# A change to a kernel

A Trainium2 kernel in raw Bass. Each change is traced through the code before it is run; then its result is given, and at the end why.

## The inputs

From the reference program:

~~~python
D_MODEL = 2048
BATCH = 1
SEQ = 256
DEPTH = 1
MEM_LEN = 256
MIX_W = D_MODEL
LRU_W = MIX_W // 4
LRU_BLOCKS = 4
LRU_CONV = 4
LRU_C = 8.0
ML_W = 3 * MIX_W // 8
ML_HEADS = 4
ML_DH = ML_W // ML_HEADS
ML_QKV_BLOCK = 4
ML_CONV = 4
ML_CHUNK = 128
MO_W = MIX_W - LRU_W - ML_W
MO_HEADS = 6
MO_DH = MO_W // MO_HEADS
MOBA_BLOCK = 256
MOBA_TOPK = 3
MOBA_Q_CHUNK = 16
XA_HEADS = 4
XA_DH = 128
XA_W = XA_HEADS * XA_DH
RMS_EPS = 1e-6
LN_EPS = 1e-5
NEG_INF = -1e30
SPLIT_SIZES = (LRU_W, LRU_W, ML_W, ML_W, ML_W, ML_HEADS, ML_HEADS, MO_W, MO_W, MO_W, MO_W)
IN_COLS = sum(SPLIT_SIZES)
SPLIT_POINTS = tuple(int(v) for v in np.cumsum(SPLIT_SIZES)[:-1])
DEPTH_2 = 2
GRID_W = 64
CTX_LEN = 256
N_MIXERS = 2
N_POOL_LAYERS = (DEPTH_2 + N_MIXERS - 1) // N_MIXERS
N_MLA_LAYERS = DEPTH_2 // N_MIXERS
POOL_WIDTH = D_MODEL
POOL_GROUPS = 4
POOL_GROUP_DIM = POOL_WIDTH // POOL_GROUPS
POOL_WINDOWS = (2, 4, 8, 16)
MLA_HEADS = 16
Q_LORA_RANK = 512
KV_LORA_RANK = 512
Q_BLOCK = 128
def setup_inputs(seed=0):
    out = dict(first_inputs(seed))
    for name, value in second_inputs(seed + 1).items():
        if name != "x":
            out[name + "_2"] = value
    return out
def setup_inputs(seed=0):
    import zlib
    import numpy as np
    out = dict(_drawn_inputs(seed))
    spreads = {}
    factors = {'mix_norm_g': 2.87,
     'lru_ba': 8.0,
     'lru_bx': 8.0,
     'ml_conv_b': 5.031,
     'ml_bi': 64.0,
     'ml_norm_g': 7.864,
     'xa_norm_g': 8.0,
     'mem_norm_g': 8.0,
     'ada_b_2': 3.274,
     'pool_b_grp_2': 8.0,
     'mla_q_norm_2': 3.429}
    for name, (base, spread) in spreads.items():
        noise = np.random.default_rng([zlib.crc32(name.encode()), seed]).standard_normal(out[name].shape)
        drawn = base * np.exp(spread * noise) if base else spread * noise
        out[name] = jnp.asarray(drawn.astype(out[name].dtype))
    for name, factor in factors.items():
        out[name] = (out[name] * factor).astype(out[name].dtype)
    return out
~~~

## The kernel

This version passes the check below. Parts that the changes do not touch are left out, as marked.

~~~python
from contextlib import ExitStack
import numpy as np
import concourse.bass as bass
from concourse import mybir
F32 = mybir.dt.float32
F32R = mybir.dt.float32r
ACT = mybir.ActivationFunctionType
ALU = mybir.AluOpType
AX = mybir.AxisListType
P = 128
T = 256
D = 2048
KD = D // P
GW = 512
KC = 4
# ... lines 16 to 28 left out
        self.width = width or tiles * P
        self.pack = pack
        self.half = half
        self.src = src
        self.dest = dest
        self.col0 = col0
        self.korder = korder or list(range(chunks))
# ... lines 36 to 41 left out
def plan(steps):
# ... lines 43 to 45 left out
    last = {}
    for p in steps:
        p.chunk0, p.tile0 = chunk, tile
# ... lines 49 to 54 left out
        if p.banks != banks:
            turn, banks = 0, p.banks
        if p.first is not None:
            turn = p.first
        for i in range(p.groups):
            for n in range(p.tiles):
                if p.banks == 2:
                    bank = 2 * (i % 2) + n // 2
                    count[p.freed[n]] += 1
                    p.bank[i, n], p.bank_wait[i, n] = bank, None if n % 2 else last.get(bank)
# ... lines 65 to 70 left out
                p.bank[i, n], p.bank_wait[i, n] = bank, last.get(bank)
# ... lines 72 to 106 left out
XAK, XAV = 32, 36
CT0 = 16
YT0 = 32
KT, KTOK = 67, 73
MIXED = [16 + n for n in range(16)] + [67, 68, 69, 70, 48, 49, 50, 51]
# ... lines 112 to 114 left out
class Steps:
    def __init__(self, sem, order):
        self.sem, self.order, self.done = sem, {key: n + 1 for n, key in enumerate(order)}, 0
        self.chain = None
    def inc(self, ins, *key):
        self.done += 1
        assert self.order[key] == self.done, (key, self.order[key], self.done)
        ins.then_inc(self.sem, 1)
        if self.chain:
            self.chain.wait_ge(self.sem, self.done)
    def wait(self, eng, *key):
        eng.wait_ge(self.sem, self.order[key])
def build(nc, a, out):
# ... lines 128 to 131 left out
    kv = Product("kv", wkv, 4, 2, 4, 1, "root1", half=1, dest=XAK, banks=5, by_token=(1,))
    win_a = Product("win_a", w_in, 4, 6, 4, 1, "root1", dest=LX, by_token=(4,))
    win_b = Product("win_b", w_in, 4, 1, 3, 1, "root1", dest=LX + 24, col0=6 * GW)
    win_c = Product("win_c", w_in, 4, 6, 4, 1, "root1", dest=MIXED, col0=3336, banks=4, by_token=(3,))
# ... lines 136 to 138 left out
    xo = Product("xo", wo, 1, 4, 4, 1, "add1", src="ps", dest=0, banks=6, first=1)
# ... lines 140 to 144 left out
    kr = Product("kr", mw_in, 1, 1, 1, 2, "copy2", dest=("kr", 0), col0=2 * GW, width=64, pack="twice", banks=6)
# ... lines 146 to 157 left out
    products = [kv, win_a, win_b, win_c, mixa, mixo, xq, xo] + pool_chain + [cq, mg01, mg2, ckv, kr, mg3]
# ... lines 159 to 163 left out
    def chunk_of(p, i, j):
        return p.chunk0 + (MO_ORDER.index((i, j)) if p is mo else p.chunks * i + j)
    ada = {win_a: 1, po: 2}
# ... lines 167 to 173 stand in the diff
              xq: {(0, 1): 2, (0, 3): 2}, xo: {(0, 0): 4},
              pu[3]: {(0, 2): 1, (0, 3): 1}, pu[0]: {(0, 0): 1, (0, 1): 1, (0, 2): 2, (0, 3): 2}}
    STRIP0, STRIP1, FIRST_ROWS = 24, 76, 64
    SPARSE[po] = {(i, j): 2 if (i, j) < (3, 2) else 0 for i in range(4) for j in range(4)}
    UNITS, unit = {}, 0
    for p in products:
        for key in [(p.name, i, j) for i in range(p.groups) for j in range(p.chunks)]:
            n = SPARSE[p].get(key[1:], 0) if p in SPARSE else ada.get(p, 0)
            UNITS[key] = list(range(unit, unit + n))
# ... lines 183 to 187 left out
    with ctx:
        def sb(name, shape, dt=F32):
            return ctx.enter_context(nc.sbuf_tensor(name, shape, dt))
        def sem(name):
            return ctx.enter_context(nc.semaphore(name))
        all_steps = []
        def steps(name, order):
            st = Steps(sem(name), order)
            all_steps.append((name, st))
            return st
        BIG = sb("big", [P, NB, T])
        BIGR = nc.alloc_sbuf_tensor_at("big_rounded", [P, NB, T], F32R, offset=nc.sbuf_base - NB * T * 4)
        XS_AT = nc.sbuf_base
        XS = sb("operand", [P, KD, 2, 2 * T], F32R)
        PS_AT = nc.sbuf_base
        PS = sb("operand_small", [P, KC, 2, 2 * T], F32R)
        XSF = nc.alloc_sbuf_tensor_at("scratch", [P, KD, 2, 2 * T], F32, offset=XS_AT)
        PSF = nc.alloc_sbuf_tensor_at("scratch_small", [P, KC, 2, 2 * T], F32, offset=PS_AT)
        RAW = sb("raw", [P, 2, KC, GW])
# ... lines 207 to 212 left out
        PV = sb("vectors", [P, 3 * P])
# ... lines 214 to 217 left out
        ident = sb("ident", [P, P])
        ones = sb("ones", [P, P])
        RST = sb("rstd", [P, T])
        small = sb("small", [P, 64])
# ... lines 222 to 228 left out
        raw_ready = [[sem(f"raw_ready{n}{h}") for h in range(2)] for n in range(2)]
        hi_ready, lo_ready, chunk_done, tile_done = sem("hi_ready"), sem("lo_ready"), sem("chunk_done"), sem("tile_done")
        dve_freed, act_freed = sem("bank_freed_dve"), sem("bank_freed_act")
        gate_ready, resid = sem("gate_ready"), sem("residual_step")
        heads_high = sem("heads_high")
        ada_loaded = [sem("ada_loaded0"), sem("ada_loaded1")]
        late_loaded = [sem(f"late_loaded{n}") for n in range(2)]
        ada_summed, rows_moved, rows_turned = sem("ada_summed"), sem("ada_rows_moved"), sem("ada_rows_turned")
        gate_rows_in = sem("gate_rows_in")
        ada_link = sem("ada_link")
        strips_done, strip_columns = sem("ada_strips_done"), sem("strip_columns")
        freed = {"dve": dve_freed, "act": act_freed}
        ident_in, blocks_in, mask_in, vec_in = [sem(n + "_in") for n in ("ident", "blockmask", "mlmask", "vectors")]
        mem_in, x_in, ctx_in = [[sem(f"{n}_in{q}") for q in range(4)] for n in ("mem", "x", "ctx")]
        ctx_rows_in = [sem(f"ctx_rows_in{h}") for h in range(2)]
        hf_ready, xh_ready, xs_ready = sem("normed"), sem("operand_high"), sem("operand_ready")
        out_done, md = sem("out_done"), sem("modulation_step")
        tile = lambda t: BIG[:, t, :]
        def spare(n):
            return XSF[:, n // 2, n % 2, T:2 * T]
        SMALL = PSF[:, :, :, :].rearrange("p k a t -> p (k a t)")
        blockmask, mlmask = spare(19)[:, 0:P], spare(19)[:, P:2 * P]
# ... lines 251 to 269 stand in the diff
            u -= max(0, min(u, STRIP1) - STRIP0)
            return 4 * u if u <= 160 - (STRIP1 - STRIP0) else 640 - 4 * (STRIP1 - STRIP0) + 2 * (u - 160 + STRIP1 - STRIP0)
# ... lines 272 to 301 left out
        def act_high(act, p, i, j):
            c = chunk_of(p, i, j)
            slot = c % 2
            for h in range(2):
                act.wait_ge(raw_ready[slot][h], 16 * (c // 2 + 1))
                if c >= 2:
                    act.wait_ge(chunk_done, 2 * (c - 2) + h + 1)
# ... lines 309 to 312 left out
        def dve_low(dve, p, i, j, parts=(0, 1)):
            c = chunk_of(p, i, j)
            slot = c % 2
            for h in parts:
# ... lines 317 to 321 left out
                ins.then_inc(lo_ready, 1)
        def wait_tile(eng, p, i, n):
            if i in p.by_token:
                n |= 1
            if n < p.tiles - 1:
                eng.wait_ge(tile_done, p.tile0 + n + 1 + (p.tiles - 1) * i)
            else:
                eng.wait_ge(chunk_done, 2 * (chunk_of(p, i, p.chunks - 1) + 1))
# ... lines 330 to 349 left out
        def act_evac(act, p, i, only=None):
            for n in range(p.tiles) if only is None else [only]:
# ... lines 352 to 354 left out
                elif p.kind == "copy2":
# ... lines 356 to 358 left out
                    if p.dest[0] == "pool_u":
                        if p.dest[1] < 3:
                            act.wait_ge(split_lo, splits[f"pp{p.dest[1] + 1}"] + n + 1)
# ... lines 362 to 397 left out
                elif p.kind == "gate2":
                    wait_tile(act, p, i, n)
                    if p is pgate[2]:
                        act.wait_ge(split_lo, splits["pp0"] + 4)
# ... lines 402 to 410 left out
        def dve_evac(dve, p, i, only=None):
            for n in range(p.tiles) if only is None else [only]:
# ... lines 413 to 442 left out
                elif p.kind == "root1":
                    wait_tile(dve, p, i, n)
                    nc.vector.tensor_tensor(d, PB[p.bank[i, n]][:, 0:T], RM if p is kv else RST[:, :], ALU.mult).then_inc(dve_freed, 1)
# ... lines 446 to 559 left out
        def pe_block(pe, p, i, j, n, k):
            slot = (p.chunk0 + p.chunks * i + j) % 2
            bank = PB[p.bank[i, n]]
            kk = p.korder[j] * KC + k
            hi, lo = HI[:, slot, k, n * P:(n + 1) * P], LO[:, slot, k, n * P:(n + 1) * P]
            first, last = j == 0 and k == 0, j == p.chunks - 1 and k == KC - 1
            if p.seqs == 1:
                x, out_ = (XS if p.src == "xs" else PS)[:, kk, :, p.half * T:(p.half + 1) * T], own_half(p, bank, n)
                first = first and not (p.banks == 2 and n % 2)
            elif p.src == "mixed":
                x, out_ = PS[:, kk - 12] if kk >= 12 else XS[:, kk], bank[:, :]
            else:
                x, out_ = (XS if p.src == "xs" else PS)[:, kk], bank[:, :]
            if p is cq:
                x, out_ = XS[:, kk, :, 0:T + 2], bank[:, 0:T + 2]
            if p.two_sums:
                pe.matmul(bank[:, :].rearrange("p (s t) -> p s t", s=2), hi, x, start=first, stop=False, skip_group_check=True)
            else:
                pe.matmul(out_, hi, x[:, 0, :], start=first, stop=False, skip_group_check=True)
                pe.matmul(out_, hi, x[:, 1, :], start=False, stop=False, skip_group_check=True)
            return pe.matmul(out_, lo, x[:, 0, :], start=False, stop=last, skip_group_check=True)
        def pe_bank(pe, p, i, n):
            if p.bank_wait[i, n]:
                pe.wait_ge(freed[p.bank_wait[i, n][0]], p.bank_wait[i, n][1])
# ... lines 584 to 599 left out
        def pe_chunk(pe, p, i, j, slab=None, between=None):
            c = p.chunk0 + p.chunks * i + j
            for h in range(2):
# ... lines 603 to 606 left out
                for n in range(p.tiles):
# ... lines 608 to 613 left out
                    elif h == 1 and j == p.chunks - 1:
                        ins.then_inc(tile_done, 1)
# ... lines 616 to 619 left out
        def pe_rope_keys(pe):
            slot, bank = kr.chunk0 % 2, PB[kr.bank[0, 0]][:, :]
            pe_bank(pe, kr, 0, 0)
            for h in range(2):
                pe.wait_ge(lo_ready, 2 * kr.chunk0 + h + 1)
# ... lines 625 to 629 left out
                ins.then_inc(chunk_done, 1)
        def pe_modulation(pe, u):
            if in_strips(u):
                pe_strips(pe, u)
            else:
                pe_ada(pe, u // 8)
        def pe_half(pe, p, j, seq, tiles, last):
            c = p.chunk0 + j
            for h in range(2):
                pe.wait_ge(lo_ready, 2 * c + h + 1)
                for n in tiles:
                    if seq and h == 0 and j == 0:
                        pe_bank(pe, p, 0, n)
                    for k in (2 * h, 2 * h + 1):
                        slot, kk = c % 2, p.korder[j] * KC + k
                        hi, lo = HI[:, slot, k, n * P:(n + 1) * P], LO[:, slot, k, n * P:(n + 1) * P]
                        x, out_ = XS[:, kk, :, seq * T:(seq + 1) * T], PB[p.bank[0, n]][:, seq * T:(seq + 1) * T]
# ... lines 647 to 649 left out
                if last and n == p.tiles - 1:
                    ins.then_inc(chunk_done, 1)
        def pe_tile(pe, p, n):
            if n == 0:
                pe.wait_ge(lo_ready, 2 * p.chunk0 + 1)
            pe_bank(pe, p, 0, n)
            for k in range(KC):
                if n == 0 and k == 2:
                    pe.wait_ge(lo_ready, 2 * p.chunk0 + 2)
                ins = pe_block(pe, p, 0, 0, n, k)
            if n == p.tiles - 1:
                ins.then_inc(chunk_done, 2)
            else:
                ins.then_inc(tile_done, 1)
        def pe_value_tile(pe, p, m):
            slot, n = p.chunk0 % 2, 2 * m + 1
            pe_bank(pe, p, 0, n)
            values = lambda buf, k: buf[:, slot, k, :].rearrange("p (n d) -> p n d", d=P)[:, 1:4:2, :]
            for t in range(2):
                tokens, out_ = slice(P * (2 * m + t), P * (2 * m + t + 1)), PB[p.bank[0, n]][:, T * t:T * t + T]
# ... lines 670 to 673 left out
            if m:
                ins.then_inc(chunk_done, 2)
            else:
                ins.then_inc(tile_done, 1)
# ... lines 678 to 743 left out
        def load_rows(eng, rows, src, h, loaded):
            eng.dma_start(rows[:, h], src[h * P:(h + 1) * P, :]).then_inc(loaded[h], 16)
        def row_squares(act, rows, h, sums, loaded):
            act.wait_ge(loaded[h], 16)
# ... lines 748 to 764 left out
        def dve_operand(dve, n, first, last):
            def low(k):
                dve.wait_ge(xh_ready, n["xh0"] + k + 1)
                hf, hi, lo = hf_tile(n, k), n["dst"](k, 0).bitcast(F32), n["dst"](k, 1)
                if n["shift"] is None:
                    nc.vector.tensor_sub(lo, hf, hi).then_inc(xs_ready, 1)
                else:
                    nc.vector.scalar_tensor_tensor(lo, hf, n["shift"](k), hi, ALU.add, ALU.subtract).then_inc(xs_ready, 1)
# ... lines 773 to 804 left out
        sc_act = sem("silu_c_sigmoid")
# ... lines 806 to 814 left out
        root_table = sem("root_table")
        front_act = steps("front_act_steps", [("h0", k) for k in range(4)] + [("hm", q) for q in range(1, 4)]
# ... lines 817 to 819 left out
        SQF = [BIG[:, 64:68, :], BIG[:, 68:72, :], BIG[:, 40:44, :], BIG[:, 44:48, :]]
        four_of = lambda t0, q: BIG[:, t0 + 4 * q:t0 + 4 * q + 4, :]
# ... lines 822 to 828 stand in the diff
                    if i == 0:
                        front_dve.wait(pe, "lm", j)
                    pe_chunk(pe, kv, i, j, slab_after(kv, i, j))
# ... lines 832 to 846 left out
                            ins = pe.matmul(PB[6][:, 0:T], ones[:, :], SQF[0][:, k, :], start=k == 0, stop=k == 3)
                        front_pe.inc(ins, "rx")
# ... lines 849 to 862 stand in the diff
                        front_act.inc(ins, "h0", k)
                if name != "h0":
                    front_act.inc(ins, name, q)
            def squares(t0, q, name):
                front_act.inc(s(SQF[q], four_of(t0, q), ACT.Square), name, q)
            memory_high = lambda q: channels_high(1, CT0, "mem_g", q, mem_in, "hm" if q else "h0")
# ... lines 869 to 874 stand in the diff
            memory_high(3)
            squares(CT0, 0, "sm")
            act_high(act, kv, 0, 2)
# ... lines 878 to 883 stand in the diff
            front_pe.wait(act, "rm")
            front_act.inc(s(RM, PB[5][:, 0:T], ACT.Sqrt, bias=EPS, scale=1.0 / D), "rm")
            for j in range(4):
                act_high(act, kv, 1, j)
# ... lines 888 to 915 left out
        def dve_front(dve):
            v, st = nc.vector, front_dve
            dve_setup(dve)
            dve.wait_ge(vec_in, 16)
            def channels_low(half, t0, gain, q, high, name):
                if high != "h0":
                    front_act.wait(dve, high, q)
                for k in range(4):
                    if high == "h0":
                        front_act.wait(dve, "h0", k)
# ... lines 926 to 934 left out
            memory_low = lambda q: channels_low(1, CT0, "mem_g", q, "hm" if q else "h0", "lm")
            x_low = lambda q: channels_low(0, 0, "mix_g", q, "hx", "lx")
            memory_low(0)
            dve_low(dve, kv, 0, 0)
            memory_low(1)
            dve_low(dve, kv, 0, 1)
            memory_low(2)
            memory_low(3)
            dve_low(dve, kv, 0, 2)
# ... lines 944 to 949 stand in the diff
            assert place["c"] == CCOL and place["c_ctx"] == CCOL + 16
            setup.wait(dve, "silu")
# ... lines 952 to 954 left out
            for j in range(4):
                dve_low(dve, kv, 1, j)
                if j == 0:
                    dve_evac(dve, kv, 0)
                x_low(j)
                if j == 2:
                    dve.wait_ge(ident_in, 16)
# ... lines 962 to 987 left out
            dve_low(dve, win_c, 0, 0)
            dve_evac(dve, win_b, 0)
            dve_strip_columns(dve)
# ... lines 991 to 1003 stand in the diff
                sp_chunk(sp, kv, 1, q)
            sp_product(sp, win_a)
            sp_product(sp, win_b)
        ends = {"pe": sem("stage_end_pe"), "act": sem("stage_end_act"), "dve": sem("stage_end_dve")}
# ... lines 1008 to 1012 left out
                if other != me:
                    eng.wait_ge(ends[other], stages[me])
# ... lines 1015 to 1020 stand in the diff
            st.inc(v.reciprocal(t, t), "rec")
            st.wait(dve, "rec")
            st.inc(v.tensor_tensor(z, y, t, ALU.mult), "z")
            st.wait(dve, "z")
# ... lines 1025 to 1036 stand in the diff
        MW = spare(18)[:, 0:72].rearrange("p (n t o) -> p n t o", n=3, t=6)
        mw_in = sem("ml_w_in")
        gb = small[:, 56:58]
        CCOL = 32
        sp4, spt, spz, spz2 = small[:, 0:4], small[:, 4:8], small[:, 8:12], small[:, 12:16]
        xc, ra, ix, lq = (lambda b, n=n: spare(n + b) for n in (0, 4, 8, 12))
        gb_in = sem("gate_bias_in")
# ... lines 1044 to 1072 left out
            lru_dve.inc(v.scalar_tensor_tensor(sp4, spz, 2.0, spt, ALU.mult, ALU.add), "sp")
# ... lines 1074 to 1120 left out
        split_hi, split_lo = sem("split_high"), sem("split_low")
        splits = {}
# ... lines 1123 to 1129 left out
        def dve_split(dve, name, k, src, dst, hi):
            dve.wait_ge(split_hi, splits[name] + k + 1)
            nc.vector.tensor_sub(dst, src, hi.bitcast(F32)).then_inc(split_lo, 1)
        def rows(n):
            return spare(n)[0:4, :]
        rF, rY, rT, rZ, rZ2, rB, rE, rM = (rows(n) for n in (26, 27, 22, 23, 24, 28, 29, 30))
# ... lines 1136 to 1143 left out
        fg_in, sel_in, lw_in = sem("forget_rows_in"), sem("sel_in"), sem("lru_w_in")
        mg_dve = steps("mg_dve", [("f",), ("i",)] + [(n,) for n in l1p_names()] + [("fm",), ("lf",), ("b0",), ("b1",),
# ... lines 1146 to 1149 left out
        def act_rates(act):
            s = nc.scalar.activation
            mg_dve.wait(act, "bm")
# ... lines 1153 to 1156 left out
        def act_weights(act, h):
            mg_dve.wait(act, "t", h)
# ... lines 1159 to 1189 left out
        def dve_weights(dve):
            v, st = nc.vector, mg_dve
            mg_pe.wait(dve, "cols")
# ... lines 1193 to 1200 left out
        def pe_mgates(pe):
            mg_act.wait(pe, "s1")
            mg_dve.wait(pe, "qe")
# ... lines 1204 to 1439 left out
        def act_beside(act, c):
# ... lines 1441 to 1470 left out
            elif c == 5:
                act_silu(act, 5)
                mg_dve.wait(act, "f")
# ... lines 1474 to 1511 left out
        def dve_beside(dve, c):
# ... lines 1513 to 1531 left out
            elif c == 5:
# ... lines 1533 to 1536 left out
                dve_low(dve, win_c, 1, 2)
                for n in range(3, 9):
                    dve_blocks(dve, n)
            elif c == 6:
                for n in range(9, 18):
# ... lines 1542 to 1549 stand in the diff
            elif c == 9:
                dve_maxima(dve)
            elif c == 10:
# ... lines 1553 to 1601 left out
        def pe_middle(pe):
# ... lines 1603 to 1606 left out
            pe.wait_ge(split_lo, splits["lru"] + 4)
# ... lines 1608 to 1653 left out
        dist_in = sem("distances_in")
        scale_o = float(P) ** -0.5
# ... lines 1656 to 1671 stand in the diff
        cr_out = lambda h: PB[5] if h % 2 == 0 else PB[xq.bank[0, 0]]
        cr_operand = lambda h, part: PS[:, h, part, 0:T]
        def pe_cross_scores(pe, h):
# ... lines 1675 to 1678 left out
            cr_pe.inc(ins, "s", h)
        def pe_cross(pe):
            def turn(h):
                cr_dve.wait(pe, "nr", h, 1)
                if h >= 2:
                    cr_act.wait(pe, "pt", h - 2)
                for kt in range(2):
                    for qt in range(2):
                        ins = pe.transpose(cr_turned(h)[:, kt * T + qt * P:kt * T + (qt + 1) * P],
                                           CL(h)[:, qt, kt * P:(kt + 1) * P], ident[:, :])
                cr_pe.inc(ins, "t", h)
            def output(h):
                cr_act.wait(pe, "pt", h)
                if h >= 2:
                    pe.wait_ge(split_lo, splits["xo"] + h - 1)
                for kt in range(2):
                    ins = pe.matmul(cr_out(h)[:, 0:T], cr_v(h)[:, kt * P:(kt + 1) * P], CP(h)[:, kt, :],
# ... lines 1696 to 1714 stand in the diff
            def turned(h):
                cr_pe.wait(act, "t", h)
                if h >= 2:
                    cr_pe.wait(act, "o", h - 2)
                cr_act.inc(s(CP(h).rearrange("p a t -> p (a t)"), cr_turned(h)[:, :], ACT.Copy), "pt", h)
            def high(h):
                cr_pe.wait(act, "o", h)
                act_split(act, "xo", h, cr_out(h)[:, 0:T], cr_operand(h, 0))
# ... lines 1723 to 1735 stand in the diff
        def dve_cross(dve):
            v, st = nc.vector, cr_dve
            def maxima(h):
                m = cr_stat(h)
                cr_pe.wait(dve, "s", h)
                st.inc(v.tensor_reduce(m[:, 0:2], cr_scores(h)[:, :].rearrange("p (q t) -> p q t", q=2), AX.X, ALU.max), "mx", h)
                st.inc(v.tensor_scalar(m[:, 0:2], m[:, 0:2], -scale_o, None, ALU.mult), "nm", h)
            def probs(h):
                m = cr_stat(h)
                cr_act.wait(dve, "e", h, 1)
                st.inc(v.reciprocal(m[:, 2:4], m[:, 2:4]), "rs", h)
                for qt in range(2):
                    st.inc(v.tensor_scalar(CL(h)[:, qt, :], CL(h)[:, qt, :], m[:, 2 + qt:3 + qt], None, ALU.mult), "nr", h, qt)
            def low(h):
                dve_split(dve, "xo", h, cr_out(h)[:, 0:T], cr_operand(h, 1), cr_operand(h, 0))
            dve_evac(dve, xq, 0, 0)
            dve_evac(dve, xq, 0, 1)
            maxima(0)
# ... lines 1754 to 1768 stand in the diff
        mb_zz = steps("moba_z_dve", [("z", h) for h in range(6)])
        mb_pe = steps("moba_pe", [("v",), ("s", 0), ("s", 1), ("t", 0), ("s", 2), ("t", 1), ("o", 0),
                                  ("s", 3), ("t", 2), ("o", 1), ("s", 4), ("t", 3), ("o", 2), ("s", 5), ("t", 4), ("o", 3),
                                  ("t", 5), ("o", 4), ("o", 5)])
        mb_act = steps("moba_act", [("v",), ("e", 0, 0), ("e", 0, 1), ("pt", 0)]
                       + [x for h in range(1, 6) for x in (("e", h, 0), ("e", h, 1), ("pt", h))])
        mb_dve = steps("moba_dve", [x for h in range(6) for x in
                                    [("l", h), ("mx", h), ("nm", h)] + ([("o", h - 2)] if h >= 2 else [])
# ... lines 1777 to 1781 left out
        def pe_moba(pe, c):
# ... lines 1783 to 1793 left out
            def turn_probs(h):
                mb_dve.wait(pe, "nr", h, 1)
                if h:
                    mb_act.wait(pe, "pt", h - 1)
# ... lines 1798 to 1802 left out
            def output(h):
                mb_act.wait(pe, "pt", h)
                if h:
                    mb_dve.wait(pe, "o", h - 1)
                else:
                    mb_act.wait(pe, "v")
                for kt in range(2):
                    ins = pe.matmul(PB[7][:, 0:T], tile(MV[h])[:, kt * P:(kt + 1) * P], MP(h)[:, kt, :],
                                    start=kt == 0, stop=kt == 1)
                mb_pe.inc(ins, "o", h)
            if c == 0:
                pe.wait_ge(dve_freed, win_c.free0 + 24)
# ... lines 1815 to 1829 left out
        def act_moba(act, c):
# ... lines 1831 to 1834 left out
            def exponentials(h):
                mb_dve.wait(act, "nm", h)
                if h >= 2:
                    mb_pe.wait(act, "t", h - 2)
                for qt in range(2):
                    mb_act.inc(s(ML(h)[:, qt, :], ML(h)[:, qt, :], ACT.Exp, bias=mb_stat(h)[:, qt:qt + 1], scale=scale_o,
                                 accum_out=mb_stat(h)[:, 2 + qt:3 + qt]), "e", h, qt)
            def probs(h):
                mb_pe.wait(act, "t", h)
                if h >= 2:
                    mb_pe.wait(act, "o", h - 2)
                mb_act.inc(s(MP(h).rearrange("p a t -> p (a t)"), PB[6][:, :], ACT.Copy), "pt", h)
            if c == 0:
                act.wait_ge(dve_freed, win_c.free0 + 24)
# ... lines 1849 to 1868 left out
        def dve_moba(dve, c):
            v, st, sl = nc.vector, mb_dve, slopes(6)
            def maxima(h):
                mb_pe.wait(dve, "s", h)
                if h >= 2:
                    mb_pe.wait(dve, "t", h - 2)
                st.inc(v.scalar_tensor_tensor(ML(h), DIST, sl[h] / scale_o, PB[5][:, :].rearrange("p (q t) -> p q t", q=2),
                                              ALU.mult, ALU.add), "l", h)
                st.inc(v.tensor_reduce(mb_stat(h)[:, 0:2], ML(h), AX.X, ALU.max), "mx", h)
                st.inc(v.tensor_scalar(mb_stat(h)[:, 0:2], mb_stat(h)[:, 0:2], -scale_o, None, ALU.mult), "nm", h)
            def probs(h):
                mb_act.wait(dve, "e", h, 1)
                st.inc(v.reciprocal(mb_stat(h)[:, 2:4], mb_stat(h)[:, 2:4]), "rs", h)
                for qt in range(2):
                    st.inc(v.tensor_scalar(ML(h)[:, qt, :], ML(h)[:, qt, :], mb_stat(h)[:, 2 + qt:3 + qt], None, ALU.mult),
                           "nr", h, qt)
            def output(h):
                mb_pe.wait(dve, "o", h)
                st.inc(v.tensor_tensor(tile(MZ[h]), PB[7][:, 0:T], tile(MZ[h]), ALU.mult), "o", h)
# ... lines 1888 to 1910 left out
        def dve_mods(dve, l, turn):
            v = nc.vector
            dve.wait_ge(rows_turned, turn + 1)
            four_cols = lambda ap: ap.rearrange("p (b n) -> p b n", n=4)
            for w in range(2):
                v.tensor_tensor(four_cols(MODS[:, 2 + w, :]), turned(turn)[:, w, 0:4, :], four_cols(V[f"ada_b{l}"][:, 0:16]), ALU.add).then_inc(md, 1)
                v.tensor_tensor(four_cols(MODS[:, w, :]), turned(turn)[:, w, 4:8, :], four_cols(V[f"ada_b{l}"][:, 16:32]), ALU.add).then_inc(md, 1)
# ... lines 1918 to 1928 left out
        def dve_gates(dve, l, turn):
            v = nc.vector
            dve.wait_ge(rows_turned, turn + 1)
            four_cols = lambda ap: ap.rearrange("p (b n) -> p b n", n=4)
            for w in range(2):
                v.tensor_tensor(four_cols(MODS[:, 4 + w, :]), turned(turn)[:, w, 8:12, :], four_cols(V[f"ada_b{l}"][:, 32:48]), ALU.add).then_inc(md, 1)
# ... lines 1935 to 1950 left out
        def pe_mixo(pe):
# ... lines 1952 to 1954 left out
            for c in range(8):
                i, j = divmod(c, 2)
                if c < 2:
                    pe.wait_ge(split_lo, splits["mo"] + (2, 6)[c])
# ... lines 1959 to 1974 left out
        def pe_query_end(pe):
            c = xq.chunk0 + 3
            pe.wait_ge(lo_ready, 2 * c + 1)
# ... lines 1978 to 1980 left out
            ins.then_inc(chunk_done, 1)
            pe_modulation(pe, UNITS["xq", 0, 3][0])
            pe.wait_ge(lo_ready, 2 * c + 2)
            for n in range(4):
                for k in (2, 3):
                    ins = pe_block(pe, xq, 0, 3, n, k)
                ins.then_inc(chunk_done if n == 3 else tile_done, 1)
# ... lines 1988 to 1991 left out
        def act_mixo(act):
# ... lines 1993 to 2001 left out
            for c in range(8):
# ... lines 2003 to 2005 left out
                if c == 1:
                    act.wait_ge(split_lo, splits["mo"] + 6)
                    for h in range(2):
                        load_rows(act, CTX_ROWS, a["ctx_2"][0], h, ctx_rows_in)
                    for q in range(4):
                        act.dma_start(four_of(CT0, q), a["ctx_t"][:, 4 * q:4 * q + 4, :]).then_inc(ctx_in[q], 16)
# ... lines 2012 to 2020 left out
            for j in range(4):
# ... lines 2022 to 2024 left out
                if j == 1:
                    act.wait_ge(chunk_done, 2 * (mixo.chunk0 + 8))
                if j in (1, 2):
                    act_norm_high(act, norms["pre0c"], 4 * j - 4, 4 * j)
                if j == 3:
# ... lines 2030 to 2033 left out
                    s(small[:, 63:64], EPS, ACT.Exp).then_inc(exp_table, 1)
        def dve_mixo(dve):
# ... lines 2036 to 2076 left out
            ctx_dve.wait(dve, "rx")
            dve_low(dve, xo, 0, 0, (0,))
# ... lines 2079 to 2103 stand in the diff
            pe_half(pe, pu[3], 0, 1, (0, 1), False)
            sums(3)
# ... lines 2106 to 2111 left out
            if slab_after(pu[3], 0, 1) is not None:
                pe_modulation(pe, slab_after(pu[3], 0, 1))
            pe_pools(pe)
        def act_xo(act):
            def squares(i):
                for n in range(4):
                    k = 4 * i + n
                    act.wait_ge(dve_freed, xo.free0 + k + 1)
# ... lines 2120 to 2122 left out
            nc.scalar.activation(small[:, 63:64], EPS, ACT.Sqrt).then_inc(root_table, 1)
# ... lines 2124 to 2167 left out
        PADW = T + 16
        UPAD = flat[:, 64 * T:64 * T + 4 * 2 * PADW].rearrange("p (n s t) -> p n s t", n=4, s=2)
# ... lines 2170 to 2173 left out
        edges_in = sem("edge_factors_in")
# ... lines 2175 to 2185 left out
        def dve_pool(dve, g, n):
# ... lines 2187 to 2192 left out
            src, width = UPAD[:, n], PADW
# ... lines 2194 to 2204 left out
            last = "el"
            if g:
# ... lines 2207 to 2209 left out
                last = "er"
            st.wait(dve, last, g, n)
# ... lines 2212 to 2215 left out
        def act_pooled(act, g, n):
            pool_dve.wait(act, "p", g, n)
            if g < 3:
                act.wait_ge(chunk_done, 2 * (pg[g + 1].chunk0 + 1))
# ... lines 2220 to 2226 left out
        def act_gated(act, q):
            last = pg[0] if q == 3 else pgate[0]
            act.wait_ge(chunk_done, 2 * (last.chunk0 + last.chunks))
# ... lines 2230 to 2235 left out
        def act_pools(act):
# ... lines 2237 to 2277 left out
            nc.scalar.activation(small[:, 63:64], EPS, ACT.Sqrt).then_inc(root_table, 1)
# ... lines 2279 to 2398 left out
        def pe_po_half(pe, j, h, seqs):
            c = po.chunk0 + 4 * 3 + j
            pe.wait_ge(lo_ready, 2 * c + h + 1)
            for n in range(4):
                for k in (2 * h, 2 * h + 1):
                    slot, kk = c % 2, po.korder[j] * KC + k
# ... lines 2405 to 2444 left out
        def act_shift_columns(act, k0, k1):
            out_, shift = shift_of(k0, k1, 0)
# ... lines 2447 to 2449 left out
        def dve_shift_columns(dve, k0, k1):
            out_, shift = shift_of(k0, k1, 1)
# ... lines 2452 to 2702 left out
            post_pe.inc(pe.matmul(PB[5][:, T:2 * T], ones[:, :], tile(68), start=True, stop=True, skip_group_check=True), "kv")
# ... lines 2704 to 2749 left out
        before = lambda j, u, n: divmod(4 * j + u - n, 4)
        out_bank = lambda u: PB[6] if u == 3 else PB[4]
        def pe_pairs(pe):
# ... lines 2753 to 2776 left out
            def probs(a, u):
                la_dve.wait(pe, "nr", a, u)
                if u:
                    la_act.wait(pe, "pt", a, u - 1)
                elif a:
                    la_act.wait(pe, "pt", a - 1, 3)
                for kt in range(4):
                    ins = pe.transpose(PB[7][:, kt * P:(kt + 1) * P], PP[u % 2][:, kt * P:(kt + 1) * P], ident[:, :])
                la_pe.inc(ins, "t", a, u)
            def output(a, u):
                la_act.wait(pe, "pt", a, u)
                pe.wait_ge(act_freed, ukv[a].free_act0 + 2)
                if u in (1, 2):
                    la_dve.wait(pe, "o", a, u - 1)
                elif u == 0 and a:
                    la_dve.wait(pe, "o", a - 1, 2)
                for kt in range(4):
                    ins = pe.matmul(out_bank(u)[:, 0:P], v_of(a, u // 2)[:, kt, :], PPT[u % 2][:, kt * P:(kt + 1) * P],
                                    start=kt == 0, stop=kt == 3)
                la_pe.inc(ins, "o", a, u)
# ... lines 2797 to 2849 left out
        def act_pairs(act):
            s = nc.scalar.activation
            def exponentials(a, u):
                m = AST[:, 2 * (u % 2):2 * (u % 2) + 2]
                la_dve.wait(act, "nm", a, u)
                b, w = before(a, u, 2)
                if b >= 0:
                    la_pe.wait(act, "t", b, w)
                la_act.inc(s(PP[u % 2], PB[5 + u % 2][:, :], ACT.Exp, bias=m[:, 0:1], scale=mla_scale, accum_out=m[:, 1:2]),
                           "e", a, u)
# ... lines 2860 to 2910 left out
        def dve_pairs(dve):
            v, st = nc.vector, la_dve
            def maxima(a, u):
                m = AST[:, 2 * (u % 2):2 * (u % 2) + 2]
                la_pe.wait(dve, "s", a, u)
                st.inc(v.tensor_reduce(m[:, 0:1], PB[5 + u % 2][:, :], AX.X, ALU.max), "mx", a, u)
                st.inc(v.tensor_scalar(m[:, 0:1], m[:, 0:1], -mla_scale, None, ALU.mult), "nm", a, u)
            def probs(a, u):
                m = AST[:, 2 * (u % 2):2 * (u % 2) + 2]
                la_act.wait(dve, "e", a, u)
                st.inc(v.reciprocal(m[:, 1:2], m[:, 1:2]), "rs", a, u)
                st.inc(v.tensor_scalar(PP[u % 2], PP[u % 2], m[:, 1:2], None, ALU.mult), "nr", a, u)
            def output(a, u):
                h, qt = u // 2, u % 2
                la_pe.wait(dve, "o", a, u)
                st.inc(v.tensor_tensor(OT[:, h, qt * P:(qt + 1) * P], out_bank(u)[:, 0:P],
                                       BIG[:, GATES[2 * a + h], qt * P:(qt + 1) * P], ALU.mult), "o", a, u)
# ... lines 2928 to 3033 left out
        SQS = small[:, 4:12].rearrange("p (i h) -> p h i", h=2)
# ... lines 3035 to 3040 left out
        def pe_token_part(pe, i, j, h, n):
            slot = chunk_of(mo, i, j) % 2
# ... lines 3043 to 3100 left out
        def act_mo(act):
# ... lines 3102 to 3112 left out
            for h in range(2):
                act_squares(act, 3, h)
                end_dve.wait(act, "b", h)
                last = SQS[:, h, 3:4]
                end_act.inc(s(last, last, ACT.Sqrt, bias=RT[:, h:h + 1], scale=1.0 / D), "r", h)
        def dve_by_gates(dve, i, h):
            end_act.wait(dve, "q", i, h)
            cols = slice(GW * i, GW * (i + 1))
            nc.vector.tensor_tensor(halves(YT[:, h, cols]), halves(PB[mo.bank[i, h]][:, :]), GATE[i], ALU.mult).then_inc(dve_freed, 1)
        def dve_mo(dve):
# ... lines 3123 to 3133 left out
            for h in range(2):
# ... lines 3135 to 3138 left out
                for i in range(4):
                    cols = slice(GW * i, GW * (i + 1))
# ... lines 3141 to 3152 left out
        def sp_out(sp):
            for n in range(8):
                h, cols = n // 4, slice(GW * (n % 4), GW * (n % 4 + 1))
# ... lines 3156 to 3251 left out
~~~

## The check

Each version is built for the chip and then run in the instruction-level simulator with its race detector on. The run must end, and the outputs must be finite and agree with the reference within bounds. A version can fail by a data race, a semaphore race, a deadlock, NaN or inf, wrong values, a read of memory that it has not written, or a refusal by the build. The simulator fills memory that was never written with NaN and refuses most reads of bytes that still belong to an earlier tile.

## Change 1, to the kernel above

~~~diff
--- before.py
+++ after.py
@@ -167,7 +167,7 @@
     ada.update({p: 1 for p in pu})
     ada.update({p: 2 for p in pg + pgate + uq[1:]})
     ada.update({p: 1 for p in ukv[0:7]})
-    SPARSE = {win_c: {divmod(c, 4): 2 for c in range(1, 24, 2)},
+    SPARSE = {win_c: {divmod(c, 4): 2 for c in (1, 3, 5, 7, 9, 10, 13, 15, 17, 19, 21, 23)},
               mixa: {key: 2 for key in ((0, 1), (1, 0), (1, 1), (2, 0), (2, 1), (3, 1))},
               mixo: {(i, 1): 2 for i in range(4)},
               mg2: {(0, 1): 1, (0, 2): 1}, ckv: {(0, j): 2 for j in range(4)}, kr: {(0, 0): 1},
@@ -251,19 +251,21 @@
         block = ctx.enter_context(nc.Block())
         narrow = lambda buf: buf.rearrange("p k (a n) -> p (k a) n", n=P)
         def sp_chunk(sp, p, i, j):
+            for h in range(2):
+                sp_chunk_half(sp, p, i, j, h)
+        def sp_chunk_half(sp, p, i, j, h):
             c = chunk_of(p, i, j)
             slot = c % 2
             cols = slice(p.col0 + p.stride * i, p.col0 + p.stride * i + p.width)
-            for h in range(2):
-                if c >= 2:
-                    sp.wait_ge(lo_ready, 2 * (c - 2) + h + 1)
-                if p is kr:
-                    src = p.w[8 * h * P:8 * (h + 1) * P, cols].rearrange("(k p) n -> p k n", p=P)
-                    sp.dma_start(narrow(RAW[:, slot, 2 * h:2 * h + 2, :])[:, :, 0:64], src).then_inc(raw_ready[slot][h], 16)
-                    continue
-                row = (p.korder[j] * KC + 2 * h) * P
-                src = p.w[row:row + 2 * P, cols].rearrange("(k p) n -> p k n", p=P)
-                sp.dma_start(RAW[:, slot, 2 * h:2 * h + 2, 0:p.width], src).then_inc(raw_ready[slot][h], 16)
+            if c >= 2:
+                sp.wait_ge(lo_ready, 2 * (c - 2) + h + 1)
+            if p is kr:
+                src = p.w[8 * h * P:8 * (h + 1) * P, cols].rearrange("(k p) n -> p k n", p=P)
+                sp.dma_start(narrow(RAW[:, slot, 2 * h:2 * h + 2, :])[:, :, 0:64], src).then_inc(raw_ready[slot][h], 16)
+                return
+            row = (p.korder[j] * KC + 2 * h) * P
+            src = p.w[row:row + 2 * P, cols].rearrange("(k p) n -> p k n", p=P)
+            sp.dma_start(RAW[:, slot, 2 * h:2 * h + 2, 0:p.width], src).then_inc(raw_ready[slot][h], 16)
         def in_strips(u):
             return STRIP0 <= u < STRIP1
         def links(u):
@@ -822,7 +824,7 @@
         operand_of = lambda half, q, part: XS[:, 4 * q:4 * q + 4, part, half * T:(half + 1) * T]
         def pe_front(pe):
             setup.wait(pe, "ones")
-            for n in range(33):
+            for n in range(27):
                 pe.matmul(PB[7][:, 0:P], ones[:, :], ones[:, :], start=True, stop=True, skip_group_check=True)
             for i in range(2):
                 for j in range(4):
@@ -849,14 +851,15 @@
             pe_product(pe, win_b)
         def act_front(act):
             s = nc.scalar.activation
-            act.dma_start(PV[:, :], a["vectors"]).then_inc(vec_in, 16)
-            act.dma_start(ident[:, :], a["ident"]).then_inc(ident_in, 16)
+            act.dma_start(PV[:, 0:32], a["vectors"][:, 0:32]).then_inc(vec_in, 16)
             setup.wait(act, "eps")
             s(small[:, 63:64], EPS, ACT.Sigmoid).then_inc(sc_act, 1)
             act.wait_ge(vec_in, 16)
             def channels_high(half, t0, gain, q, loaded, name):
                 act.wait_ge(loaded[q], 16)
                 for k in range(4):
+                    if name == "h0" and k == 2:
+                        act.wait_ge(loaded[q], 32)
                     ins = s(operand_of(half, q, 0)[:, k, :], tile(t0 + 4 * q + k), ACT.Copy,
                             scale=V[gain][:, 4 * q + k:4 * q + k + 1])
                     if name == "h0":
@@ -869,6 +872,8 @@
             x_high = lambda q: channels_high(0, 0, "mix_g", q, x_in, "hx")
             memory_high(0)
             act_high(act, kv, 0, 0)
+            act.dma_start(PV[:, 32:3 * P], a["vectors"][:, 32:3 * P]).then_inc(vec_in, 16)
+            act.dma_start(ident[:, :], a["ident"]).then_inc(ident_in, 16)
             memory_high(1)
             act_high(act, kv, 0, 1)
             memory_high(2)
@@ -878,6 +883,7 @@
             for q in range(1, 4):
                 squares(CT0, q, "sm")
             act_high(act, kv, 0, 3)
+            act.wait_ge(vec_in, 32)
             for v, name in enumerate(("c", "c_ctx")):
                 s(SC[:, v, :], V[name], ACT.Sigmoid).then_inc(sc_act, 1)
             s(small[:, 63:64], EPS, ACT.Sqrt).then_inc(root_table, 1)
@@ -944,6 +950,7 @@
             for q in range(1, 4):
                 add_squares("sm", "am", q)
             dve_low(dve, kv, 0, 3)
+            dve.wait_ge(vec_in, 32)
             dve.wait_ge(sc_act, 3)
             setup.inc(v.tensor_tensor(SC[:, :, :], SC[:, :, :], PV[:, CCOL:CCOL + 32].rearrange("p (v k) -> p v k", v=2),
                                       ALU.mult), "silu")
@@ -991,13 +998,14 @@
         def sp_front(sp):
             def load(t0, src, q, loaded):
                 sp.dma_start(four_of(t0, q), src[:, 4 * q:4 * q + 4, :]).then_inc(loaded[q], 16)
-            load(CT0, a["mem_t"], 0, mem_in)
-            sp_chunk(sp, kv, 0, 0)
+            for h in range(2):
+                sp.dma_start(BIG[:, CT0 + 2 * h:CT0 + 2 * h + 2, :], a["mem_t"][:, 2 * h:2 * h + 2, :]).then_inc(mem_in[0], 16)
+                sp_chunk_half(sp, kv, 0, 0, h)
             load(CT0, a["mem_t"], 1, mem_in)
             sp_chunk(sp, kv, 0, 1)
             load(CT0, a["mem_t"], 2, mem_in)
+            sp_chunk(sp, kv, 0, 2)
             load(CT0, a["mem_t"], 3, mem_in)
-            sp_chunk(sp, kv, 0, 2)
             sp_chunk(sp, kv, 0, 3)
             for q in range(4):
                 load(0, a["x_t"], q, x_in)
@@ -1015,6 +1023,9 @@
         def l1p_names():
             return ["den", "rec", "z", "z2", "h17"] + [f"h{c}" for c in (15, 13, 11, 9, 7, 5, 3)] + ["l1p"]
         def dve_log1p(dve, st, y, t, z, z2, out_):
+            dve_log1p_begin(dve, st, y, t, z, z2)
+            dve_log1p_end(dve, st, t, z, z2, out_)
+        def dve_log1p_begin(dve, st, y, t, z, z2):
             v = nc.vector
             st.inc(v.tensor_scalar(t, y, 2.0, None, ALU.add), "den")
             st.wait(dve, "den")
@@ -1025,12 +1036,15 @@
             st.inc(v.tensor_tensor(z2, z, z, ALU.mult), "z2")
             st.wait(dve, "z2")
             st.inc(v.tensor_scalar(t, z2, 1.0 / 17, None, ALU.mult), "h17")
-            last = "h17"
-            for c in (15, 13, 11, 9, 7, 5, 3):
-                st.wait(dve, last)
-                last = f"h{c}"
-                st.inc(v.scalar_tensor_tensor(t, t, 1.0 / c, z2, ALU.add, ALU.mult), last)
-            st.wait(dve, last)
+            for last, c in ((17, 15), (15, 13), (13, 11)):
+                st.wait(dve, f"h{last}")
+                st.inc(v.scalar_tensor_tensor(t, t, 1.0 / c, z2, ALU.add, ALU.mult), f"h{c}")
+        def dve_log1p_end(dve, st, t, z, z2, out_):
+            v = nc.vector
+            for last, c in ((11, 9), (9, 7), (7, 5), (5, 3)):
+                st.wait(dve, f"h{last}")
+                st.inc(v.scalar_tensor_tensor(t, t, 1.0 / c, z2, ALU.add, ALU.mult), f"h{c}")
+            st.wait(dve, "h3")
             st.inc(v.scalar_tensor_tensor(out_, t, 1.0, z, ALU.add, ALU.mult), "l1p")
             st.wait(dve, "l1p")
         LW = SMALL[:, 0:8 * P].rearrange("p (b o) -> p b o", o=P)
@@ -1542,8 +1556,9 @@
                     dve_blocks(dve, n)
             elif c == 7:
                 mg_act.wait(dve, "exp")
-                dve_log1p(dve, mg_dve, rY, rT, rZ, rZ2, rZ)
+                dve_log1p_begin(dve, mg_dve, rY, rT, rZ, rZ2)
             elif c == 8:
+                dve_log1p_end(dve, mg_dve, rT, rZ, rZ2, rZ)
                 dve_forget(dve)
                 dve_lru_gates(dve, 0)
                 dve_lru_gates(dve, 1)
@@ -1656,16 +1671,16 @@
         AST = small[:, 46:56]
         HEADS = 4
         cr_pe = steps("cross_pe", [("s", h) for h in range(4)]
-                      + [("t", 0), ("t", 1), ("o", 0), ("t", 2), ("o", 1), ("t", 3), ("o", 2), ("o", 3)])
-        cr_act = steps("cross_act", [("e", 0, 0), ("e", 0, 1), ("e", 1, 0), ("e", 1, 1), ("pt", 0),
-                                     ("e", 2, 0), ("e", 2, 1), ("pt", 1), ("e", 3, 0), ("e", 3, 1), ("pt", 2), ("pt", 3)])
-        cr_dve = steps("cross_dve", [("mx", 0), ("nm", 0), ("mx", 1), ("nm", 1)]
+                      + [("t", 0), ("t", 1), ("o", 0), ("o", 1), ("t", 2), ("t", 3), ("o", 2), ("o", 3)])
+        cr_act = steps("cross_act", [("e", 0, 0), ("e", 0, 1), ("e", 1, 0), ("e", 1, 1),
+                                     ("e", 2, 0), ("e", 2, 1), ("pt", 0), ("e", 3, 0), ("e", 3, 1), ("pt", 1), ("pt", 2), ("pt", 3)])
+        cr_dve = steps("cross_dve", [(n, h) for h in range(3) for n in ("mx", "nm")]
                        + [x for h in range(4) for x in [("rs", h), ("nr", h, 0), ("nr", h, 1)]
-                          + ([("mx", h + 2), ("nm", h + 2)] if h < 2 else [])])
+                          + ([("mx", 3), ("nm", 3)] if h == 0 else [])])
         exp_table = sem("exp_table")
         cr_q, cr_k, cr_v = (lambda h: tile(40 + h)), (lambda h: tile(XAK + h)), (lambda h: tile(XAV + h))
-        cr_stat = lambda h: AST[:, 4 * (h % 2):4 * (h % 2) + 4]
-        CL = lambda h: BIG[:, 66 + 2 * (h % 2):68 + 2 * (h % 2), :]
+        cr_stat = lambda h: small[:, 20 + 4 * h:24 + 4 * h]
+        CL = lambda h: BIG[:, (66, 68, 50, 52)[h]:(68, 70, 52, 54)[h], :]
         CP = lambda h: BIG[:, 70 + 2 * (h % 2):72 + 2 * (h % 2), :]
         cr_scores = lambda h: PB[xq.bank[0, h]]
         cr_turned = lambda h: PB[6 + h % 2]
@@ -1696,19 +1711,20 @@
                                     start=kt == 0, stop=kt == 1)
                 cr_pe.inc(ins, "o", h)
             turn(0)
-            for h in range(HEADS):
-                if h + 1 < HEADS:
-                    turn(h + 1)
-                if h == 2:
-                    pe_modulation(pe, UNITS["xo", 0, 0][2])
-                output(h)
+            turn(1)
+            output(0)
+            output(1)
+            turn(2)
+            turn(3)
+            pe_modulation(pe, UNITS["xo", 0, 0][2])
+            output(2)
+            pe_xo_half(pe, 0, 0)
+            output(3)
         def act_cross(act):
             s = nc.scalar.activation
             def exponentials(h):
                 m = cr_stat(h)
                 cr_dve.wait(act, "nm", h)
-                if h >= 2:
-                    cr_pe.wait(act, "t", h - 2)
                 for qt in range(2):
                     cr_act.inc(s(CL(h)[:, qt, :], cr_scores(h)[:, qt * T:(qt + 1) * T], ACT.Exp, bias=m[:, qt:qt + 1], scale=scale_o,
                                  accum_out=m[:, 2 + qt:3 + qt]), "e", h, qt)
@@ -1723,13 +1739,13 @@
             prime(act, "cross", act_high)
             exponentials(0)
             exponentials(1)
+            exponentials(2)
             turned(0)
-            exponentials(2)
+            exponentials(3)
             turned(1)
-            exponentials(3)
             high(0)
+            high(1)
             turned(2)
-            high(1)
             turned(3)
             high(2)
             high(3)
@@ -1754,15 +1770,15 @@
             dve_evac(dve, xq, 0, 2)
             maxima(1)
             dve_evac(dve, xq, 0, 3)
+            maxima(2)
             probs(0)
-            maxima(2)
+            maxima(3)
             probs(1)
-            maxima(3)
             probs(2)
+            probs(3)
             low(0)
-            probs(3)
+            low(1)
             dve_low(dve, xo, 0, 0, (1,))
-            low(1)
             low(2)
             low(3)
         mb_z = steps("moba_z_act", [("z", h) for h in range(6)])
@@ -2079,25 +2095,26 @@
         xo_act = steps("xo_act_steps", [("s", k) for k in range(16)] + [("r",)] + [("x", q) for q in range(4)] + [("r1",)])
         xo_pe = steps("xo_pe", [("s", i) for i in range(4)] + [("r1",)])
         xo_dve = steps("xo_dve_steps", [(a, i) for i in range(4) for a in ("a2", "a1")] + [("r",)] + [("x", q) for q in range(1, 4)] + [("r1",)] + [("x1", k) for k in range(16)])
-        def pe_xo_chunk(pe, i):
-            for h in range(2):
-                pe.wait_ge(lo_ready, 2 * (xo.chunk0 + i) + h + 1)
-                if i == 0:
-                    pe.wait_ge(split_lo, splits["xo"] + 2 * h + 2)
-                for n in range(4):
-                    if h == 0:
-                        pe_bank(pe, xo, i, n)
-                    for k in (2 * h, 2 * h + 1):
-                        ins = pe_block(pe, xo, i, 0, n, k)
-                    if h and n < 3:
-                        ins.then_inc(tile_done, 1)
-                ins.then_inc(chunk_done, 1)
+        def pe_xo_half(pe, i, h):
+            pe.wait_ge(lo_ready, 2 * (xo.chunk0 + i) + h + 1)
+            if i == 0:
+                pe.wait_ge(split_lo, splits["xo"] + 2 * h + 2)
+            for n in range(4):
+                if h == 0:
+                    pe_bank(pe, xo, i, n)
+                for k in (2 * h, 2 * h + 1):
+                    ins = pe_block(pe, xo, i, 0, n, k)
+                if h and n < 3:
+                    ins.then_inc(tile_done, 1)
+            ins.then_inc(chunk_done, 1)
         def pe_xo(pe):
             def sums(i):
                 xo_dve.wait(pe, "a1", i)
                 xo_pe.inc(pe.matmul(PB[5][:, 0:T], ones[:, :], SQM[0], start=i == 0, stop=i == 3), "s", i)
             for i in range(4):
-                pe_xo_chunk(pe, i)
+                for h in range(2):
+                    if (i, h) != (0, 0):
+                        pe_xo_half(pe, i, h)
                 if i:
                     sums(i - 1)
             pe.wait_ge(xs_ready, norms["pre0c"]["xs0"] + 4)
~~~

### Trace

1. The hunks in order.
 - SPARSE[win_c]: odd chunk 11 becomes chunk 10, so the modulation units move from key (2,3) to (2,2).
 - sp_chunk is split by half into sp_chunk_half (RAW, raw_ready, lo_ready).
 - pe_front: 33 warm-up matmuls into PB[7] become 27.
 - act_front: the "vectors" load is split into columns 0:32 and 32:384, both on vec_in; the ident load moves; a wait for 32 on mem_in[0] is added at k == 2.
 - act_front and dve_front: `wait_ge(vec_in, 32)` is added before the c columns are used.
 - sp_front: mem_t quarter 0 is loaded in two DMAs; kv chunk 2 goes ahead of mem quarter 3.
 - dve_log1p is split into begin (c == 7) and end (c == 8).
 - Cross attention: step orders, cr_stat, CL and the call order change.
 - pe_xo_chunk becomes pe_xo_half; half (0,0) moves into pe_cross.

2. SPARSE. The set still has 12 chunks of 2 units, so unit numbers stay in order and the total is unchanged. Chunk 10 is divmod(10,4) = (2,2). Consumers go through UNITS or slab_after. The win_c loops in pe_middle and the beside functions are left out, so whether a hard-coded key names (2,3) cannot be seen.

3. sp_chunk_half. With c = 0 no wait occurs; with c = 2, h = 1 the wait is lo_ready 2, as before. `continue` became `return` in a function run once per half. Same DMAs and increments; closed.

4. vec_in. Does the first wait for 16 admit the second DMA's increments? DMA 1 posts 16. ACT issues DMA 2 only after `act.wait_ge(vec_in, 16)`, through memory_high(0) and act_high, so every wait of 16 on ACT is met by DMA 1 alone. DVE's `dve.wait_ge(vec_in, 16)` in dve_front can pass only once the count reaches 16. DMA 2 is issued after the count is already 16, so those 16 are DMA 1's. The Trainium skill's page on DMA warns of two DMAs in flight sharing a semaphore; here they are not in flight together. Closed.

5. Which columns are read between 16 and 32? CCOL = 32, and `assert place["c"] == CCOL` puts c and c_ctx at 32:64. Columns 0:32 hold two 16-column vectors. The early readers use mem_g (memory_high, memory_low). In ACT's order the new wait sits after act_high(kv,0,3), before c; in DVE's it sits after dve_low(kv,0,3), before PV[:, CCOL:CCOL+32]. The place table is left out; 32 columns ahead of c fit exactly mem_g and mix_g. The other vectors are read after the front's 32 wait on ACT and DVE. Does PE read PV? No printed line does so.

6. mem_in[0] now reaches 32. ACT waits 16 for k = 0, 1 and 32 for k = 2, 3. Are the two DMAs on SP in flight together? sp_front issues mem half 0, RAW half 0, mem half 1, RAW half 1, and nothing waits between mem half 0 and mem half 1. Both increment mem_in[0]. ACT's `act.wait_ge(loaded[q], 16)` can therefore be met by increments from the second DMA. Does any line force DMA 1 first? For c = 0 there is no `c >= 2` wait, and both halves are issued by one queue.

7. What does that order mean on the chip? The Trainium skill's page on DMA says that completion is not FIFO per issuing engine, that each participating engine posts its own +1, and that an intermediate wait with two DMAs sharing a semaphore can pass before the first has landed. Here both are [128, 2, 256] copies over 16 engines. Some engines could post both +1s before another posts its first, so 16 can be reached with CT0 partitions still stale. ACT then reads tile(16), k = 0, while DMA 1 may still write it. Is the situation already present elsewhere in the passing code? Printed loads use separate semaphores: raw_ready per slot and half, ctx_in[q], x_in[q], ctx_rows_in[h], loaded per h. raw_ready[slot][h] is reused, but chunk c+2 is issued only after lo_ready, which follows the consumer's wait. In the printed loads the habit is one semaphore per in-flight load, and this hunk breaks it.

8. Could something hold DMA 2 until the wait at 16 has passed? ACT first runs the vec DMA, the Sigmoid and the vec_in wait; SP waits on none of them. So both DMAs are in flight together on every schedule, and the wait value 16 lies below the total of 32. That is a wait that different increments can meet.

9. Cross orders, checked by hand.
 - cr_pe: s0..s3, turn 0, turn 1, o0, o1, t2, t3, o2, o3, equal to the list.
 - cr_act: e0, e1, e2, pt0, e3, pt1, pt2, pt3, equal to the calls; high(h) uses the split counter.
 - cr_dve: mx/nm 0, 1, 2, probs(0), mx/nm 3, probs 1, 2, 3, equal.

10. Cross deadlock. PE turn(2) waits nr 2 and pt 0; output(2) waits pt 2 and `splits["xo"] + 1`, low(0). low(0) waits high(0), after o0. ACT turned(2) waits t2 and o0. DVE low(0) follows probs(3), which needs e3; ACT issues e3 after turned(0), which needs t0, which needs nr 0. No cycle. pe_xo_half(0,0) waits lo_ready half 0, split_lo + 2 (low(1)), and pe_bank. DVE's printed order, low(0), low(1), dve_low(xo,0,0,(1,)), low(2), never needs PE's half 0.

11. Cross memory. cr_stat moves to small[:, 20:36], and CL 2, 3 to tiles 50 to 53. Tiles 48 to 51 appear in MIXED; whether 50 to 53 or small 20:36 are live then rests on lines left out. The xo banks come from first=1 with banks=6; o2 and o3 go to PB[5] and PB[xq.bank[0,0]]. Output(3) writes cr_out(3) after xo half 0 has begun; whether xo's four banks include it depends on left-out plan lines.

12. log1p. begin issues den to h11, end issues h9, h7, h5, h3, l1p with waits on h11 to h3. The step order equals l1p_names. rT, rZ, rZ2 must survive between c == 7 and c == 8; DVE's other work there is not all printed.

13. Weighing. Steps 6 to 8 give a fault met at the very start of the run: two unordered DMAs on SP increment mem_in[0], and ACT waits for 16 out of 32. A race detector that follows which increments can satisfy a wait should report it there, ahead of anything in the cross attention. The stale read of tile 16 is the same fault as a data race, but the wait is its origin. The forecast is a semaphore race, with a pass possible only if the checker takes the two increments as ordered by their common queue.

Verdict before the run: it fails with a semaphore race (chance of passing: 30 in 100).

### Result

The version failed with a semaphore race.

~~~text
SemaphoreRace: Activation (I-1251) waits for semaphore $128 mem_in0 >= 16, which can be met by SP (I-55) (incremented it to 16) and also by SP (I-57) (incremented it to 32): on hardware the wait may pass after either.
~~~

## Trying a fix

Steps 6 to 8 found this fault. `mem_in0` ($128) is `mem_in[0]`; Activation's I-1251 is its wait for 16. SP's I-55 and I-57 are the two half loads, raising it to 16 and 32. The second half needs its own semaphore.

~~~diff
--- before.py
+++ after.py
@@ -242,4 +242,5 @@
         mem_in, x_in, ctx_in = [[sem(f"{n}_in{q}") for q in range(4)] for n in ("mem", "x", "ctx")]
         ctx_rows_in = [sem(f"ctx_rows_in{h}") for h in range(2)]
+        mem_tail_in = sem("mem_tail_in")
         hf_ready, xh_ready, xs_ready = sem("normed"), sem("operand_high"), sem("operand_ready")
         out_done, md = sem("out_done"), sem("modulation_step")
@@ -860,5 +861,5 @@
                 for k in range(4):
                     if name == "h0" and k == 2:
-                        act.wait_ge(loaded[q], 32)
+                        act.wait_ge(mem_tail_in, 16)
                     ins = s(operand_of(half, q, 0)[:, k, :], tile(t0 + 4 * q + k), ACT.Copy,
                             scale=V[gain][:, 4 * q + k:4 * q + k + 1])
@@ -1000,5 +1001,5 @@
                 sp.dma_start(four_of(t0, q), src[:, 4 * q:4 * q + 4, :]).then_inc(loaded[q], 16)
             for h in range(2):
-                sp.dma_start(BIG[:, CT0 + 2 * h:CT0 + 2 * h + 2, :], a["mem_t"][:, 2 * h:2 * h + 2, :]).then_inc(mem_in[0], 16)
+                sp.dma_start(BIG[:, CT0 + 2 * h:CT0 + 2 * h + 2, :], a["mem_t"][:, 2 * h:2 * h + 2, :]).then_inc(mem_tail_in if h else mem_in[0], 16)
                 sp_chunk_half(sp, kv, 0, 0, h)
             load(CT0, a["mem_t"], 1, mem_in)
~~~

Each half load now has a semaphore that only it raises, so each wait for 16 has one source, and both halves stay in flight. The second DMA on `vec_in` is issued after Activation's wait for 16, so that sharing stays safe. One semaphore more should fit. The larger risk is a hidden fault: left-out users of tiles 50 to 53, of `small[:, 20:36]`, or of the later vector columns. Chance of passing: 77 in 100.

The patched version passed the check.

The patched version passed, so the fault is gone and no further one showed. The patch cures it: each half load has its own semaphore, and no SP wait was added, so both halves may still overlap. Nothing of the change is given up. The forecast's risk about left-out users of tiles and columns did not appear. The patched version was not run on a chip.

## Why change 1 failed

A wait for a count is unsafe when an increment that it did not count can meet it in place of one that it counted and is ordered neither after the wait nor after the increments that it counted. SP has no wait between the two half loads, so the second had no such order. The Trainium skill's DMA page gives the hardware ground: completion is not FIFO per issuer, and each participating engine posts its own +1.

The kernel before the change had one load of quarter 0, so 16 meant all of it.

A chip could be harmed too: ACT could read CT0 tiles before they land (not run). `vec_in` differs: ACT issues the second vectors load only after its own wait for 16, so its increments come after the counted ones, for DVE's wait as well.

The trace in hindsight. The forecast of a semaphore race was right, and steps 6 to 8 decided it. Step 8 is false where it says "both DMAs are in flight together on every schedule": nothing orders them, so they may be, but the first can also finish before the second starts. Step 4's closing of `vec_in` holds, and the checker accepted those lines in the patched version. Step 5's mem_g and mix_g columns rest on the left-out place table, and steps 2, 11 and 12 rest partly on left-out lines. The patched version keeps the hunks of those four steps as they were and passed, which settles their doubts for the simulator only.

To carry over. When several DMAs share a semaphore, as when one load is split, check for each wait for part of the count that every increment it does not count is ordered after the wait or after the increments it counts.
